# A change to a kernel

A Trainium2 kernel in Tile. Each change is traced through the code before it is run; then its result is given, and at the end why.

## The inputs

From the reference program:

~~~python
D_MODEL = 1024
BATCH = 1
SEQ = 256
DEPTH = 1
MIX_WIDTH = D_MODEL
HEAD_DIM = 64
ATTN_WIDTH = MIX_WIDTH // 2
GMLP_WIDTH = MIX_WIDTH - ATTN_WIDTH
N_ATTN_HEADS = ATTN_WIDTH // HEAD_DIM
N_GMLP_HEADS = GMLP_WIDTH // HEAD_DIM
GMLP_HEAD_DIM = GMLP_WIDTH // N_GMLP_HEADS
IN_PROJ_WIDTH = 3 * ATTN_WIDTH + 2 * GMLP_WIDTH
MOBA_BLOCK = 256
MOBA_TOPK = 3
Q_CHUNK = 32
GMLP_CHUNK = 128
D_FF = 2816
ROPE_THETA = 10000.0
NORM_EPS = 1e-6
N_MOD = 9
NEG_INF = -1e30
_first_inputs = first_inputs
_narrow_inputs = first_inputs
DEPTH_2 = 2
GRID_W = 64
CTX_LEN = 256
RMS_EPS = 1e-6
GN_EPS = 1e-6
NA_HEADS = 8
NA_HEAD_DIM = 64
NA_WIDTH = NA_HEADS * NA_HEAD_DIM
WIN_R = 8
WIN_C = 16
HY_WIDTH = D_MODEL - NA_WIDTH
HY_BANDS = 8
HY_EMB = 1 + 2 * HY_BANDS
HY_ORDER = 64
HY_TARGET = 1e-2
HY_FAST_PCT = 0.3
HY_SLOW_PCT = 1.5
EVEN_IN = 3 * NA_WIDTH + 3 * HY_WIDTH
EVEN_CAT = NA_WIDTH + HY_WIDTH
RET_HEADS = 4
RET_KEY_DIM = D_MODEL // RET_HEADS
RET_VAL_DIM = 2 * RET_KEY_DIM
def setup_inputs(seed=0):
    out = dict(first_inputs(seed))
    for name, value in second_inputs(seed + 1).items():
        if name != "x":
            out[name + "_2"] = value
    return out
def setup_inputs(seed=0):
    import zlib
    import numpy as np
    out = dict(_drawn_inputs(seed))
    spreads = {}
    factors = {'gmlp_ln_g': 3.032,
     'gmlp_ln_b': 2.913,
     'ctx_2': 24.954,
     'c_ctx_2': 15.047,
     'b_mod_2': 8.0,
     'norm_gain_2': 8.0,
     'na_q_gain_2': 64.0,
     'na_k_gain_2': 64.0,
     'na_rpb_2': 64.0,
     'hy_conv_b_2': 8.0,
     'hy_fw1_2': 8.0,
     'hy_fb1_2': 8.0,
     'hy_fw2_2': 7.957,
     'hy_fb2_2': 8.0,
     'hy_fw3_2': 7.97,
     'hy_fb3_2': 8.0,
     'hy_fw4_2': 7.992,
     'hy_freq_2': 8.0,
     'ret_logit_f_2': 43.832,
     'ret_logit_b_2': 43.352,
     'ret_in_2': 6.721,
     'ret_out_2': 6.771}
    for name, (base, spread) in spreads.items():
        noise = np.random.default_rng([zlib.crc32(name.encode()), seed]).standard_normal(out[name].shape)
        drawn = base * np.exp(spread * noise) if base else spread * noise
        out[name] = jnp.asarray(drawn.astype(out[name].dtype))
    for name, factor in factors.items():
        out[name] = (out[name] * factor).astype(out[name].dtype)
    return out
~~~

## The kernel

This version passes the check below. Parts that the changes do not touch are left out, as marked.

~~~python
import math
from contextlib import ExitStack
import numpy as np
import concourse.bass as bass
import concourse.tile as tile
from concourse import mybir
from concourse.masks import make_identity
F32 = mybir.dt.float32
F32R = mybir.dt.float32r
I32 = mybir.dt.int32
AF = mybir.ActivationFunctionType
OP = mybir.AluOpType
AX = mybir.AxisListType.X
P = 128
T = 256
D = 1024
ND = 8
FF = 2816
NF = 22
GROUPS = ((0, 8), (8, 16), (16, 22))
EPS = 1e-6
NEG = -1e30
VECS = (
# ... lines 24 to 30 left out
VOFF = {}
# ... lines 32 to 35 left out
NV = _o
PI_PARTS = []
# ... lines 38 to 44 left out
def _sin_coefs():
    x = np.cos(np.pi * (np.arange(400) + 0.5) / 400) * (math.pi / 2 * 1.01)
    s = x * x
    y = (np.sin(x) / x - 1.0) / s
    return [float(c) for c in np.polynomial.polynomial.polyfit(s, y, 5)]
SIN_C = _sin_coefs()
def trace(tc, A, dbg=None):
    nc = tc.nc
    es = ExitStack()
    vec = nc.vector
    act = nc.scalar
    pe = nc.tensor
    def pool(name, bufs=1, psum=False, stack=es):
        kw = {"space": bass.MemoryType.PSUM} if psum else {}
        return stack.enter_context(tc.tile_pool(name=name, bufs=bufs, **kw))
    def tl(pl, shape, dt, tag, bufs=None):
        kw = {} if bufs is None else {"bufs": bufs}
        return pl.tile(shape, dt, name=tag, tag=tag, **kw)
    def f32(ap):
        return ap.bitcast(F32)
    def dump(name, ap):
        if dbg is not None and name in dbg:
            nc.sync.dma_start(dbg[name], ap)
# ... lines 68 to 70 left out
    tpool = pool("tmp", 3)
    ps_mm = pool("psmm", 6, psum=True)
    ps_sm = pool("pssm", 2, psum=True)
    def bank(shape=None):
        return tl(ps_mm, shape or [P, 512], F32, "mm")
    def sbank(shape=None):
        return tl(ps_sm, shape or [P, 512], F32, "sm")
    vecs = tl(const, [P, NV], F32, "vecs")
    nc.scalar.dma_start(vecs, A["vecs"])
    def V(name, i=0, n=1):
        o, w = VOFF[name]
        return vecs[:, o + i:o + i + n]
# ... lines 83 to 87 left out
    yH = tl(const, [P, ND, 2 * T], F32R, "yH")
    yL = tl(const, [P, ND, 2 * T], F32R, "yL")
    def load_w(src, n):
        raw = tl(wpool, [P, 1024], F32, "wraw", 3)
        nc.sync.dma_start(raw[:, :n], src)
        H = tl(wpool, [P, 1024], F32R, "wH", 3)
        act.copy(H[:, :n], raw[:, :n])
        L = tl(wpool, [P, 1024], F32R, "wL", 3)
        vec.tensor_tensor(L[:, :n], raw[:, :n], f32(H[:, :n]), op=OP.subtract)
        return H, L
    def mm3(ps, aH, aL, bH, bL, start, stop):
        pe.matmul(ps, aH, bH, start=start, stop=False)
        pe.matmul(ps, aH, bL, start=False, stop=False)
        pe.matmul(ps, aL, bH, start=False, stop=stop)
    def split(H, L, x, copy=None):
        (copy or act.copy)(H, x)
        vec.tensor_tensor(L, x, f32(H), op=OP.subtract)
    def rsqrt(x, n, out=None):
        y = out if out is not None else tl(spool, [P, n], F32, f"rs_y{n}")
        t = tl(spool, [P, n], F32, f"rs_t{n}")
        xh = tl(spool, [P, n], F32, f"rs_x{n}")
        vec.tensor_scalar(y.bitcast(I32), x.bitcast(I32), -0.5, float(0x5F3759DF), op0=OP.mult, op1=OP.add)
        vec.tensor_scalar(xh, x, -0.5, None, op0=OP.mult)
        for _ in range(3):
            vec.tensor_tensor(t, y, y, op=OP.mult)
            vec.tensor_tensor(t, t, xh, op=OP.mult)
            vec.scalar_tensor_tensor(y, t, 1.5, y, op0=OP.add, op1=OP.mult)
        return y
    def mean_rsqrt(ps, n, count):
        x = tl(spool, [P, n], F32, f"mr_x{n}")
        vec.tensor_scalar(x, ps, 1.0 / count, EPS, op0=OP.mult, op1=OP.add)
        return rsqrt(x, n)
    mstack = ExitStack()
    mpool = pool("mods", stack=mstack)
    mod = {}
    modA = {}
    crow = {}
    for key in ("1", "l0", "c0", "l1", "c1"):
        mod[key] = tl(const, [P, 72], F32, f"mod_{key}")
        modA[key] = tl(const, [P, 24], F32, f"moda_{key}")
    def row_of(name):
        if name not in crow:
            t = tl(mpool, [P, D], F32, "crow", 2)
            src = A[name]
            nc.sync.dma_start(t, bass.AP(tensor=src.tensor, offset=src.offset, ap=[[0, P], [1, D]]))
            act.activation(t, t, AF.Silu)
            crow[name] = t
        return crow[name]
    units = []
    for ch in range(9):
        for j in range(8):
            units.append(("wada", ch, j, (("1", "c"),)))
    for ch in range(9):
        for j in range(8):
            units.append(("wmod0", ch, j, (("l0", "c_2"), ("c0", "c_ctx_2"))))
    for ch in range(9):
        for j in range(8):
            st = (("l1", "c_2"), ("c1", "c_ctx_2")) if ch < 5 else (("l1", "c_2"),)
            units.append(("wmod1", ch, j, st))
    gains = {"1": [("norm_ffn1", 0), ("norm_mix", 0), ("norm_ffn2", 0)]}
    for i in range(2):
        for k in ("l", "c"):
            gains[f"{k}{i}"] = [("norm_gain", (i * 3 + q) * 8) for q in range(3)]
    bias_of = {"1": "b_ada", "l0": "b_mod0", "c0": "b_mod0", "l1": "b_mod1", "c1": "b_mod1"}
    upos = [0]
    def pump(k):
        for _ in range(k):
            if upos[0] >= len(units):
                return
            src, ch, j, streams = units[upos[0]]
            upos[0] += 1
            raw = tl(mpool, [P, D], F32, "mraw", 3)
            nc.sync.dma_start(raw, A[src][ch * 8 + j])
            for key, c in streams:
                junk = tl(mpool, [P, D], F32, "mjunk", 1)
                vec.scalar_tensor_tensor(junk, raw, 1.0, row_of(c), op0=OP.mult, op1=OP.mult,
                                         accum_out=mod[key][:, ch * 8 + j:ch * 8 + j + 1])
            if j == 7:
                for key, c in streams:
                    m = mod[key][:, ch * 8:ch * 8 + 8]
                    vec.tensor_tensor(m, m, V(bias_of[key], ch * 8, 8), op=OP.add)
                    if ch in (1, 4, 7):
                        gn, go = gains[key][ch // 3]
                        vec.scalar_tensor_tensor(modA[key][:, ch // 3 * 8:ch // 3 * 8 + 8], m, 1.0,
                                                 V(gn, go, 8), op0=OP.add, op1=OP.mult)
                    if ch in (2, 8):
                        vec.tensor_scalar(m, m, 0.5, None, op0=OP.mult)
    def need(key, ch):
        base = {"1": 0, "l0": 72, "c0": 72, "l1": 144, "c1": 144}[key]
        n = base + ch * 8 + 8 - upos[0]
        if n > 0:
            pump(n)
    class Norm:
        def __init__(self, seg):
            self.sl = slice(seg * T, seg * T + T)
            self.acc = None
        def add(self, d):
            x = r[:, d, self.sl]
            if d == 0:
                self.acc = tl(tpool, [P, T], F32, "sqacc", 3)
                act.activation(self.acc, x, AF.Square)
                return
            sq = tl(tpool, [P, T], F32, "sq", 4)
            act.activation(sq, x, AF.Square)
            if d < ND - 1:
                vec.tensor_tensor(self.acc, self.acc, sq, op=OP.add)
            else:
                self.last = sq
        def finish(self):
            ps = sbank([P, 2])
            for tt in range(2):
                c = slice(tt * P, tt * P + P)
                pe.matmul(ps[:, tt:tt + 1], self.acc[:, c], ones1, start=True, stop=False)
                pe.matmul(ps[:, tt:tt + 1], self.last[:, c], ones1, start=False, stop=True)
            rs = mean_rsqrt(ps, 2, D)
            pb = sbank([P, T])
            for tt in range(2):
                pe.matmul(pb[:, tt * P:tt * P + P], rs[:, tt:tt + 1].to_broadcast([P, P]), ident,
                          start=True, stop=True)
            self.rb = pb
        def modulate(self, key, which):
            ch = which * 3
            need(key, ch + 1)
            for d in range(ND):
                a = modA[key][:, which * 8 + d:which * 8 + d + 1]
                sh = mod[key][:, ch * 8 + d:ch * 8 + d + 1]
                hn = tl(tpool, [P, T], F32, "hn", 3)
                vec.tensor_tensor(hn, r[:, d, self.sl], self.rb, op=OP.mult)
                act.activation(yH[:, d, self.sl], hn, AF.Identity, scale=a, bias=sh)
                yf = tl(tpool, [P, T], F32, "yf", 3)
                vec.tensor_scalar(yf, hn, a, sh, op0=OP.mult, op1=OP.add)
                vec.tensor_tensor(yL[:, d, self.sl], yf, f32(yH[:, d, self.sl]), op=OP.subtract)
    def norm_of(seg):
        n = Norm(seg)
        for d in range(ND):
            n.add(d)
        n.finish()
        return n
    def resid_add(ps, d, segs, keys, ch, norms):
        for s in segs:
            sl = slice(s * T, s * T + T)
            g = mod[keys[s]][:, ch * 8 + d:ch * 8 + d + 1]
            o = ps[:, sl] if len(segs) == 2 else ps[:, :T]
            vec.scalar_tensor_tensor(r[:, d, sl], o, g, r[:, d, sl], op0=OP.mult, op1=OP.add)
            if norms is not None:
                norms[s].add(d)
    def ffn(w_gu, w_dn, keys, gate_ch, segs, rate, norms):
        N = T * len(segs)
        joint = len(segs) == 2
        with ExitStack() as st:
            hp = pool("ffn_h", stack=st)
            nslot = 12 if joint else 24
            def up(f):
                pump(rate)
                gH, gL = load_w(A[w_gu][f], D)
                uH, uL = load_w(A[w_gu][NF + f], D)
                if joint:
                    pg = bank()
                    pu = bank()
                else:
                    pb = bank()
                    pg = pb[:, :T]
                    pu = pb[:, T:]
                for ps, H, L in ((pg, gH, gL), (pu, uH, uL)):
                    for k in range(ND):
                        w = slice(k * P, k * P + P)
                        mm3(ps, H[:, w], L[:, w], yH[:, k, :N], yL[:, k, :N], k == 0, k == ND - 1)
                sg = tl(tpool, [P, 512], F32, "sg", 2)
                act.activation(sg[:, :N], pg, AF.Silu)
                h = tl(tpool, [P, 512], F32, "hf", 2)
                vec.tensor_tensor(h[:, :N], sg[:, :N], pu, op=OP.mult)
                hH = tl(hp, [P, N], F32R, "hH", nslot)
                hL = tl(hp, [P, N], F32R, "hL", nslot)
                split(hH, hL, h[:, :N])
                return hH, hL
            def down(ps, d, k0, k1, hs, start, stop):
                H, L = load_w(A[w_dn][d][:, k0 * P:k1 * P], (k1 - k0) * P)
                for k in range(k0, k1):
                    w = slice((k - k0) * P, (k - k0) * P + P)
                    mm3(ps, H[:, w], L[:, w], hs[k][0], hs[k][1], start and k == k0, stop and k == k1 - 1)
            hs = {}
            if joint:
                for gi, (k0, k1) in enumerate(GROUPS):
                    for f in range(k0, k1):
                        hs[f] = up(f)
                    for key in keys:
                        need(key, gate_ch)
                    last = gi == len(GROUPS) - 1
                    for d in range(ND):
                        pump(rate)
                        ps = bank()
                        down(ps, d, k0, k1, hs, True, True)
                        resid_add(ps, d, segs, keys, gate_ch, norms if last else None)
            else:
                for f in range(NF):
                    hs[f] = up(f)
                need(keys[segs[0]], gate_ch)
                for d in range(ND):
                    pump(rate)
                    ps = bank([P, T])
                    for gi, (k0, k1) in enumerate(GROUPS):
                        down(ps, d, k0, k1, hs, gi == 0, gi == len(GROUPS) - 1)
                    resid_add(ps, d, segs, keys, gate_ch, norms)
    def out_proj(w, nk, H_of, L_of, N, segs, keys, ch, norms):
        for s in segs:
            need(keys[s], ch)
        for d in range(ND):
            ps = bank([P, N])
            for k0 in range(0, nk, 8):
                H, L = load_w(A[w][d][:, k0 * P:(k0 + 8) * P], D)
                for k in range(k0, k0 + 8):
                    c = slice((k - k0) * P, (k - k0) * P + P)
                    mm3(ps, H[:, c], L[:, c], H_of(k), L_of(k), k == 0, k == nk - 1)
            resid_add(ps, d, segs, keys, ch, norms)
    def proj_tm(w, n, tiles):
        out = [bank() for _ in tiles]
        for kk in range(4):
            H, L = load_w(A[w][n, kk], D)
            for j in range(2):
                k = 2 * kk + j
                c = slice(j * 512, j * 512 + 512)
                for ps, t in zip(out, tiles):
                    tk = slice(t * P, t * P + P)
                    mm3(ps, yH[:, k, tk], yL[:, k, tk], H[:, c], L[:, c], k == 0, k == ND - 1)
        return out
    def proj_fm(ps, w, n, sl):
        H, L = load_w(A[w][n], D)
        for k in range(ND):
            c = slice(k * P, k * P + P)
            mm3(ps, H[:, c], L[:, c], yH[:, k, sl], yL[:, k, sl], k == 0, k == ND - 1)
    def transpose4(src, out_copy, n=4):
        pt = bank()
        for j in range(n):
            pe.transpose(pt[:, j * P:j * P + P], src(j), ident)
        out_copy(pt[:, :n * P].rearrange("p (n q) -> p n q", n=n))
    fpool_stack = ExitStack()
    specp = pool("spec", stack=fpool_stack)
    specA = tl(specp, [P, 2, 512], F32, "specA")
    specB = tl(specp, [P, 2, 512], F32, "specB")
    specC = tl(specp, [P, 512], F32, "specC")
    def filter_spectrum():
        with ExitStack() as st:
            fp = pool("filt", stack=st)
            fwd = tl(fp, [P, 2, 512], F32, "dft_f")
            nc.sync.dma_start(fwd, A["dft_f"])
# ... lines 333 to 341 left out
            MAGIC = 12582912.0
            for li in range(3):
                K = 32 if li == 0 else 64
# ... lines 345 to 398 left out
            vec.tensor_scalar(m1, V("mask0"), -1.0, 1.0, op0=OP.mult, op1=OP.add)
            vec.tensor_scalar(specC, specA[:, 0, :], V("mask0"), None, op0=OP.mult)
            vec.scalar_tensor_tensor(specC, ps, m1, specC, op0=OP.mult, op1=OP.add)
        dump("d_specA", specA)
        dump("d_specB", specB)
    nc.scalar.dma_start(r[:, :, :T], A["xT"])
    pump(16)
    n0 = norm_of(0)
    n0.modulate("1", 0)
    nc.gpsimd.dma_start(r[:, :, T:], A["ctxT"])
    nm = [Norm(0)]
    ffn("w1_gu", "w1_dn", ["1"], 2, [0], 1, nm)
    dump("d_h1", r[:, :, :T])
    filter_spectrum()
    nm[0].finish()
    nm[0].modulate("1", 1)
    with ExitStack() as st:
        mp = pool("mix1", stack=st)
        wk = pool("mix1w", 3, stack=st)
        cs = tl(mp, [P, 2, 2, 32], F32, "rope")
        nc.gpsimd.dma_start(cs, A["rope1"])
        mask = tl(mp, [P, T], F32, "cmask")
        nc.gpsimd.dma_start(mask, A["cmask"])
# ... lines 422 to 429 left out
        for qi in range(2):
            pump(3)
            out = proj_tm("w_in", qi, (0, 1))
            dstT = tl(mp, [P, 4, T], F32, f"qkT{qi}")
            for tt in range(2):
                pv = out[tt].rearrange("p (h s e) -> p h s e", h=8, s=2)
                x1, x2 = pv[:, :, 0, :], pv[:, :, 1, :]
                c = cs[:, tt, 0, :].rearrange("p (o e) -> p o e", o=1).to_broadcast([P, 8, 32])
                s = cs[:, tt, 1, :].rearrange("p (o e) -> p o e", o=1).to_broadcast([P, 8, 32])
                rot = tl(wk, [P, 8, 2, 32], F32, "rot", 2)
                ta = tl(wk, [P, 8, 32], F32, "rota", 2)
                tb = tl(wk, [P, 8, 32], F32, "rotb", 2)
                vec.tensor_tensor(ta, x1, c, op=OP.mult)
                vec.tensor_tensor(tb, x2, s, op=OP.mult)
                vec.tensor_tensor(rot[:, :, 0, :], ta, tb, op=OP.subtract)
                ta = tl(wk, [P, 8, 32], F32, "rota", 2)
                tb = tl(wk, [P, 8, 32], F32, "rotb", 2)
                vec.tensor_tensor(ta, x2, c, op=OP.mult)
                vec.tensor_tensor(tb, x1, s, op=OP.mult)
                vec.tensor_tensor(rot[:, :, 1, :], ta, tb, op=OP.add)
                rf = rot.rearrange("p h s e -> p (h s e)")
                tk = slice(tt * P, tt * P + P)
# ... lines 452 to 456 left out
        for tt in range(2):
            t = tl(mp, [P, 512], F32, f"v1_{tt}")
            act.copy(t, out[tt])
            vt.append(t)
        def att1(qt):
            nk = (qt + 1) * P
            po = bank()
            rsum = tl(spool, [P, 8], F32, "sm_sum8")
            for h in range(8):
                rows = slice((h % 2) * 64, (h % 2) * 64 + 64)
                ps = bank([P, T])
                pe.matmul(ps[:, :nk], qT[rows, h // 2, qt * P:qt * P + P], kT[rows, h // 2, :nk],
                          start=True, stop=True)
                s = tl(wk, [P, T], F32, "a1s")
                vec.scalar_tensor_tensor(s[:, :nk], ps[:, :nk], 0.125, mask[:, T - nk:], op0=OP.mult, op1=OP.add)
                nmx = tl(spool, [P, 1], F32, "nmx")
                vec.tensor_reduce(nmx, s[:, :nk], AX, OP.max, negate=True)
                act.activation(s[:, :nk], s[:, :nk], AF.Exp, bias=nmx, accum_out=rsum[:, h:h + 1])
                pT = tl(wk, [P, 2, P], F32, "a1pT", 2)
                transpose4(lambda j: s[:, j * P:j * P + P], lambda pt: act.copy(pT[:, :qt + 1, :], pt), qt + 1)
                for kt in range(qt + 1):
                    pe.matmul(po[:, h * 64:h * 64 + 64], pT[:, kt, :], vt[kt][:, h * 64:h * 64 + 64],
                              start=kt == 0, stop=kt == qt)
            rin = tl(spool, [P, 8], F32, "sm_rin8")
            vec.reciprocal(rin, rsum)
            o = tl(mp, [P, 512], F32, "at1", 2)
            vec.tensor_tensor(o.rearrange("p (h e) -> p h e", h=8), po.rearrange("p (h e) -> p h e", h=8),
                              rin.rearrange("p (h o) -> p h o", o=1).to_broadcast([P, 8, 64]), op=OP.mult)
            return o
        def rms_rows(x, row):
            sq = tl(tpool, [P, 512], F32, "sg", 2)
            ss = tl(spool, [P, 1], F32, "rmss")
            act.activation(sq, x, AF.Square, accum_out=ss)
            rs = mean_rsqrt(ss, 1, 512)
            vec.scalar_tensor_tensor(x, x, rs, lnb[:, row, :], op0=OP.mult, op1=OP.mult)
# ... lines 492 to 499 left out
        for tt in range(2):
            t = tl(mp, [P, 512], F32, f"g1_{tt}")
            act.activation(t, gv[tt], AF.Gelu_apprx_tanh)
            gt.append(t)
        merged = []
        ats = [att1(qt) for qt in range(2)]
        for tt in range(2):
            pump(3)
            t = gt[tt]
            st6 = tl(spool, [P, 6], F32, "bn6")
# ... lines 510 to 528 left out
        for tt in range(2):
            rms_rows(ats[tt], 2)
            tk = slice(tt * P, tt * P + P)
            for half, x in ((0, ats[tt]), (1, merged[tt])):
                transpose4(lambda j: x[:, j * P:j * P + P],
                           lambda pt: split(yH[:, half * 4:half * 4 + 4, tk], yL[:, half * 4:half * 4 + 4, tk], pt))
        pump(6)
        nm = [Norm(0)]
        out_proj("w_out", 8, lambda k: yH[:, k, :T], lambda k: yL[:, k, :T], T, [0], ["1"], 5, nm)
    dump("d_h2", r[:, :, :T])
    nm[0].finish()
    nm[0].modulate("1", 2)
    nm = [Norm(0)]
    ffn("w2_gu", "w2_dn", ["1"], 8, [0], 1, nm)
    dump("d_h3r", r[:, :, :T])
    nm[0].finish()
    for d in range(ND):
        vec.scalar_tensor_tensor(r[:, d, :T], r[:, d, :T], V("norm_final", d), nm[0].rb, op0=OP.mult, op1=OP.mult)
    dump("d_x1", r[:, :, :T])
    kk0 = ["l0", "c0"]
    nC = norm_of(1)
    nC.modulate("c0", 0)
    nL = norm_of(0)
    nL.modulate("l0", 0)
    nm = [Norm(0), Norm(1)]
    ffn("fa0_gu", "fa0_dn", kk0, 2, [0, 1], 1, nm)
    dump("d_a0", r)
    nm[0].finish()
    nm[0].modulate("l0", 1)
    nm[1].finish()
    nm[1].modulate("c0", 1)
    with ExitStack() as st:
        mp = pool("mix2", stack=st)
        hyx0 = tl(mp, [P, 4, 512], F32, "hyx0")
        hyz = tl(mp, [P, 4, 512], F32, "hyz")
        with ExitStack() as st2:
            ap_ = pool("att2", stack=st2)
            wk = pool("att2w", 2, stack=st2)
            qkT = [tl(ap_, [P, 4, 512], F32, f"qk2T{i}") for i in range(2)]
# ... lines 568 to 596 left out
            def att2(qt, hb, po):
                lat = qt < 2
                for h in range(hb * 4, hb * 4 + 4):
                    rows = slice((h % 2) * 64, (h % 2) * 64 + 64)
                    qs = qT[rows, h // 2, qt * P:qt * P + P]
                    s = tl(wk, [P, 512], F32, "a2s", 3)
                    if lat:
                        ps = bank()
                        pe.matmul(ps, qs, kT[rows, h // 2, :], start=True, stop=True)
                        bt = tl(tpool, [P, T], F32, "hn", 3)
                        nc.sync.dma_start(bt, A["nabias"][h, qt])
                        vec.scalar_tensor_tensor(s[:, :T], ps[:, :T], 0.125, bt, op0=OP.mult, op1=OP.add)
                        act.activation(s[:, T:], ps[:, T:], AF.Copy, scale=0.125)
                        nk, kts = 512, (0, 1, 2, 3)
                    else:
                        ps = bank([P, T])
                        pe.matmul(ps, qs, kT[rows, h // 2, T:], start=True, stop=True)
# ... lines 614 to 629 left out
            def conv(n, dst):
                pump(1)
                ps = bank()
                proj_fm(ps, "even_hy", n, slice(0, 512))
                act.activation(dst, ps, AF.Identity, scale=V("conv_w1", n), bias=V("conv_b", n))
                d2 = dst.rearrange("p (s t) -> p s t", s=2)
                p2 = ps.rearrange("p (s t) -> p s t", s=2)
                vec.scalar_tensor_tensor(d2[:, :, 1:], p2[:, :, :T - 1], V("conv_w0", n), d2[:, :, 1:],
                                         op0=OP.mult, op1=OP.add)
                vec.scalar_tensor_tensor(d2[:, :, :T - 1], p2[:, :, 1:], V("conv_w2", n), d2[:, :, :T - 1],
                                         op0=OP.mult, op1=OP.add)
# ... lines 641 to 656 left out
        with ExitStack() as st2:
            hp = pool("hy", stack=st2)
            fwd = tl(hp, [P, 2, 512], F32, "dft_f")
            nc.sync.dma_start(fwd, A["dft_f"])
            inv = tl(hp, [P, 4, T], F32, "dft_i")
            nc.sync.dma_start(inv, A["dft_i"])
            pump(8)
            for s in range(2):
                zt = tl(hp, [P, 2, 512], F32, "zt", 2)
                for tt in range(2):
                    tk = slice(s * T + tt * P, s * T + tt * P + P)
                    transpose4(lambda j: hyz[:, j, tk],
                               lambda pt: act.copy(zt[:, tt, :].rearrange("p (n q) -> p n q", n=4), pt))
                Y = tl(hp, [P, 4, 512], F32, "hyY", 2)
# ... lines 671 to 699 left out
        nm = [Norm(0), Norm(1)]
# ... lines 701 to 703 left out
    nm[0].finish()
    nm[0].modulate("l0", 2)
    nm[1].finish()
    nm[1].modulate("c0", 2)
    nm = [Norm(0), Norm(1)]
    ffn("fb0_gu", "fb0_dn", kk0, 8, [0, 1], 1, nm)
    dump("d_b0", r)
    kk1 = ["l1", "c1"]
    nm[0].finish()
    nm[0].modulate("l1", 0)
    nm[1].finish()
    nm[1].modulate("c1", 0)
    nm = [Norm(0), Norm(1)]
    ffn("fa1_gu", "fa1_dn", kk1, 2, [0, 1], 1, nm)
    dump("d_a1", r)
    pump(len(units))
    mstack.close()
    nm[0].finish()
    nm[0].modulate("l1", 1)
    nm[1].finish()
    nm[1].modulate("c1", 1)
    with ExitStack() as st:
# ... lines 726 to 734 left out
        vec.tensor_tensor(ab, ab, lg, op=OP.min)
# ... lines 736 to 738 left out
        vec.tensor_scalar(u, e, 1.0, None, op0=OP.add)
        lu = tl(mp, [P, 8], F32, "lg_l")
        act.activation(lu, u, AF.Ln)
        vec.tensor_scalar(u, u, 1.0, None, op0=OP.subtract)
        z = tl(mp, [P, 8], F32, "lg_z")
        vec.tensor_scalar(z, u, 0.0, None, op0=OP.is_equal)
        vec.tensor_tensor(u, u, z, op=OP.add)
        rc = tl(mp, [P, 8], F32, "lg_r")
        vec.reciprocal(rc, u)
        vec.tensor_tensor(lu, lu, rc, op=OP.mult)
        vec.tensor_tensor(lu, lu, z, op=OP.add)
        vec.tensor_tensor(lu, lu, e, op=OP.mult)
        vec.tensor_scalar(lg, lg, 0.0, None, op0=OP.min)
        vec.tensor_tensor(lg, lg, lu, op=OP.subtract)
        dump("d_lg", lg)
        DL = tl(mp, [P, 4, 384], F32, "decL")
        DC = tl(mp, [P, 4, 384], F32, "decC")
        with ExitStack() as st2:
# ... lines 757 to 759 left out
            for h in range(4):
                for dst, o in ((DL, 0), (DC, 2)):
# ... lines 762 to 768 left out
                    vec.tensor_scalar(dst[:, h, :], dst[:, h, :], 1.0 / 16.0, None, op0=OP.mult)
        wk = pool("retw", 2, stack=st)
        cos, sin = cs[:, 0, :], cs[:, 1, :]
        def rope2(dst, p0, p1):
            ta = tl(tpool, [P, T], F32, "sq", 4)
            tb = tl(tpool, [P, T], F32, "yf", 3)
            vec.tensor_tensor(ta, p0, cos, op=OP.mult)
            vec.tensor_tensor(tb, p1, sin, op=OP.mult)
            vec.tensor_tensor(dst[:, 0, :T], ta, tb, op=OP.subtract)
            ta = tl(tpool, [P, T], F32, "sq", 4)
            tb = tl(tpool, [P, T], F32, "yf", 3)
            vec.tensor_tensor(ta, p0, sin, op=OP.mult)
            vec.tensor_tensor(tb, p1, cos, op=OP.mult)
            vec.tensor_tensor(dst[:, 1, :T], ta, tb, op=OP.add)
        for h in range(4):
            kT = tl(wk, [P, 2, 512], F32, "kT")
# ... lines 785 to 807 left out
            for jt in range(4):
                ps = bank([P, T])
                for j in range(2):
                    pe.matmul(ps, kT[:, j, jt * P:jt * P + P], qT[:, j, :], start=j == 0, stop=j == 1)
                src = DL if jt < 2 else DC
                o = P - (jt % 2) * P
                x = tl(tpool, [P, T], F32, "hn", 3)
                vec.tensor_tensor(x, ps, src[:, h, o:o + T], op=OP.mult)
                a = tl(wk, [P, T], F32R, "rpH", 6)
                b = tl(wk, [P, T], F32R, "rpL", 6)
                split(a, b, x)
                pH.append(a)
                pL.append(b)
# ... lines 821 to 841 left out
                def evac(pt):
                    m = tl(tpool, [P, 512], F32, "hf", 2).rearrange("p (n q) -> p n q", n=4)
                    for j in range(4):
                        vec.tensor_tensor(m[:, j, :], pt[:, j, :], sgs[j][:, ti], op=OP.mult)
                    split(mH[:, 4 * h:4 * h + 4, ti], mL[:, 4 * h:4 * h + 4, ti], m)
                transpose4(lambda j: yn[:, j * P:j * P + P], evac)
        nm = [Norm(0)]
        out_proj("ret_out", 16, lambda k: mH[:, k, :], lambda k: mL[:, k, :], T, [0], kk1, 5, nm)
    dump("d_x1m", r)
    nm[0].finish()
    nm[0].modulate("l1", 2)
    ffn("fb1_gu", "fb1_dn", kk1, 8, [0], 0, None)
    for d in range(0, ND, 2):
        nc.sync.dma_start(A["out"][:, d:d + 2, :], r[:, d:d + 2, :T])
    es.close()
def _fm(v):
    v = np.asarray(v).reshape(-1)
    return v.reshape(-1, P).T
def _ws(w):
    k, n = w.shape
    return w.reshape(k // P, P, n // P, P).transpose(2, 1, 0, 3).reshape(n // P, P, k)
def _wm(w):
    k, n = w.shape
    return w.reshape(k // 256, 2, P, n // 512, 512).transpose(3, 0, 2, 1, 4).reshape(n // 512, k // 256, P, 1024)
def _wt(w):
    k, n = w.shape
    return w.T.reshape(n // P, P, k)
def _constants():
    f = np.float32
    out = {}
    L = T
    t = np.arange(L, dtype=f) * f(1.0 / (L - 1))
    t[-1] = 1.0
    st = np.arange(7, dtype=f) / f(7)
# ... lines 876 to 884 left out
    st = np.arange(512, dtype=np.float64) / 511
# ... lines 886 to 918 left out
def _na_index():
    q = np.arange(T)
    r, c = q // 64, q % 64
    st = np.clip(c - 8, 0, 48)
    dr = r[None, :] - r[:, None] + 7
    dc = c[None, :] - c[:, None] + 15
    inside = (c[None, :] >= st[:, None]) & (c[None, :] < st[:, None] + 16)
    return np.where(inside, dr * 31 + np.clip(dc, 0, 30), 15 * 31)
# ... lines 927 to 945 left out
    for n, src in (("xT", "x"), ("ctxT", "ctx_2")):
# ... lines 947 to 977 left out
def kernel(**inputs):
# ... lines 979 to 982 left out
    for name, a in prepare({k: np.asarray(v) for k, v in inputs.items()}).items():
        arrays[f"in_{name}_dram"] = a
        aps[name] = nc.dram_tensor(f"in_{name}_dram", a.shape, mybir.dt.from_np(a.dtype), kind="ExternalInput").ap()
    aps["out"] = nc.dram_tensor("out_0_dram", (P, ND, T), F32, kind="ExternalOutput").ap()
# ... lines 987 to 992 left out
~~~

## The check

Each version is built for the chip and then run in the instruction-level simulator with its race detector on. The run must end, and the outputs must be finite and agree with the reference within bounds. A version can fail by a data race, a semaphore race, a deadlock, NaN or inf, wrong values, a read of memory that it has not written, or a refusal by the build. The simulator fills memory that was never written with NaN and refuses most reads of bytes that still belong to an earlier tile. Tile gives a tile its slot at its first write; tiles of one tag take their slots in the order in which the code first writes them, while other ready work may be reordered; a deadlock over slots is found when the kernel is built.

## Change 1, to the kernel above

~~~diff
--- before.py
+++ after.py
@@ -127,23 +127,32 @@
         modA[key] = tl(const, [P, 24], F32, f"moda_{key}")
     def row_of(name):
         if name not in crow:
-            t = tl(mpool, [P, D], F32, "crow", 2)
+            t = tl(fillp if name == "c" else mpool, [P, D], F32, f"crow_{name}")
             src = A[name]
             nc.sync.dma_start(t, bass.AP(tensor=src.tensor, offset=src.offset, ap=[[0, P], [1, D]]))
             act.activation(t, t, AF.Silu)
             crow[name] = t
         return crow[name]
     units = []
-    for ch in range(9):
-        for j in range(8):
-            units.append(("wada", ch, j, (("1", "c"),)))
-    for ch in range(9):
-        for j in range(8):
-            units.append(("wmod0", ch, j, (("l0", "c_2"), ("c0", "c_ctx_2"))))
-    for ch in range(9):
-        for j in range(8):
-            st = (("l1", "c_2"), ("c1", "c_ctx_2")) if ch < 5 else (("l1", "c_2"),)
-            units.append(("wmod1", ch, j, st))
+    def chunks(src, streams, *chs):
+        for ch in chs:
+            for j in range(8):
+                units.append((src, ch, j, streams))
+    s1 = (("1", "c"),)
+    s0 = (("l0", "c_2"), ("c0", "c_ctx_2"))
+    sB = (("l1", "c_2"), ("c1", "c_ctx_2"))
+    chunks("wada", s1, 0, 1, 2, 3, 4)
+    chunks("wmod0", s0, 0, 1)
+    chunks("wada", s1, 5, 6, 7)
+    chunks("wmod0", s0, 2)
+    chunks("wada", s1, 8)
+    chunks("wmod0", s0, 3, 4, 5, 6, 7, 8)
+    chunks("wmod1", sB, 0, 1, 2, 3, 4)
+    chunks("wmod1", sB[:1], 5, 6, 7, 8)
+    upto = {}
+    for i, (_, ch, _, streams) in enumerate(units):
+        for key, _ in streams:
+            upto[key, ch] = i + 1
     gains = {"1": [("norm_ffn1", 0), ("norm_mix", 0), ("norm_ffn2", 0)]}
     for i in range(2):
         for k in ("l", "c"):
@@ -172,11 +181,10 @@
                                                  V(gn, go, 8), op0=OP.add, op1=OP.mult)
                     if ch in (2, 8):
                         vec.tensor_scalar(m, m, 0.5, None, op0=OP.mult)
+    def pump_to(n):
+        pump(max(0, int(n) - upos[0]))
     def need(key, ch):
-        base = {"1": 0, "l0": 72, "c0": 72, "l1": 144, "c1": 144}[key]
-        n = base + ch * 8 + 8 - upos[0]
-        if n > 0:
-            pump(n)
+        pump_to(upto[key, ch])
     class Norm:
         def __init__(self, seg):
             self.sl = slice(seg * T, seg * T + T)
@@ -211,12 +219,11 @@
             for d in range(ND):
                 a = modA[key][:, which * 8 + d:which * 8 + d + 1]
                 sh = mod[key][:, ch * 8 + d:ch * 8 + d + 1]
-                hn = tl(tpool, [P, T], F32, "hn", 3)
-                vec.tensor_tensor(hn, r[:, d, self.sl], self.rb, op=OP.mult)
-                act.activation(yH[:, d, self.sl], hn, AF.Identity, scale=a, bias=sh)
-                yf = tl(tpool, [P, T], F32, "yf", 3)
-                vec.tensor_scalar(yf, hn, a, sh, op0=OP.mult, op1=OP.add)
-                vec.tensor_tensor(yL[:, d, self.sl], yf, f32(yH[:, d, self.sl]), op=OP.subtract)
+                u = tl(tpool, [P, T], F32, "hn", 4)
+                vec.scalar_tensor_tensor(u, r[:, d, self.sl], a, self.rb, op0=OP.mult, op1=OP.mult)
+                act.activation(yH[:, d, self.sl], u, AF.Identity, bias=sh)
+                vec.scalar_tensor_tensor(yL[:, d, self.sl], u, sh, f32(yH[:, d, self.sl]),
+                                         op0=OP.add, op1=OP.subtract)
     def norm_of(seg):
         n = Norm(seg)
         for d in range(ND):
@@ -231,63 +238,81 @@
             vec.scalar_tensor_tensor(r[:, d, sl], o, g, r[:, d, sl], op0=OP.mult, op1=OP.add)
             if norms is not None:
                 norms[s].add(d)
-    def ffn(w_gu, w_dn, keys, gate_ch, segs, rate, norms):
+    def ffn_steps(hp, nslot, w_gu, w_dn, keys, gate_ch, segs, norms, grouped):
         N = T * len(segs)
+        ys = slice(segs[0] * T, segs[0] * T + N)
+        def up(f):
+            gH, gL = load_w(A[w_gu][f], D)
+            uH, uL = load_w(A[w_gu][NF + f], D)
+            if N == 512:
+                pg = bank()
+                pu = bank()
+            else:
+                pb = bank()
+                pg = pb[:, :T]
+                pu = pb[:, T:]
+            for ps, H, L in ((pg, gH, gL), (pu, uH, uL)):
+                for k in range(ND):
+                    w = slice(k * P, k * P + P)
+                    mm3(ps, H[:, w], L[:, w], yH[:, k, ys], yL[:, k, ys], k == 0, k == ND - 1)
+            sg = tl(tpool, [P, 512], F32, "sg", 2)
+            act.activation(sg[:, :N], pg, AF.Silu)
+            h = tl(tpool, [P, 512], F32, "hf", 2)
+            vec.tensor_tensor(h[:, :N], sg[:, :N], pu, op=OP.mult)
+            hH = tl(hp, [P, N], F32R, "hH", nslot)
+            hL = tl(hp, [P, N], F32R, "hL", nslot)
+            split(hH, hL, h[:, :N])
+            return hH, hL
+        def down(ps, d, k0, k1, hs, start, stop):
+            H, L = load_w(A[w_dn][d][:, k0 * P:k1 * P], (k1 - k0) * P)
+            for k in range(k0, k1):
+                w = slice((k - k0) * P, (k - k0) * P + P)
+                mm3(ps, H[:, w], L[:, w], hs[k][0], hs[k][1], start and k == k0, stop and k == k1 - 1)
+        hs = {}
+        if grouped:
+            for gi, (k0, k1) in enumerate(GROUPS):
+                for f in range(k0, k1):
+                    hs[f] = up(f)
+                    yield
+                for s in segs:
+                    need(keys[s], gate_ch)
+                for d in range(ND):
+                    ps = bank([P, N])
+                    down(ps, d, k0, k1, hs, True, True)
+                    resid_add(ps, d, segs, keys, gate_ch, norms if gi == len(GROUPS) - 1 else None)
+                    yield
+        else:
+            for f in range(NF):
+                hs[f] = up(f)
+                yield
+            for s in segs:
+                need(keys[s], gate_ch)
+            for d in range(ND):
+                ps = bank([P, N])
+                for gi, (k0, k1) in enumerate(GROUPS):
+                    down(ps, d, k0, k1, hs, gi == 0, gi == len(GROUPS) - 1)
+                resid_add(ps, d, segs, keys, gate_ch, norms)
+                yield
+    def ffn(w_gu, w_dn, keys, gate_ch, segs, to, norms, filler=None, rate=0.0):
         joint = len(segs) == 2
         with ExitStack() as st:
             hp = pool("ffn_h", stack=st)
-            nslot = 12 if joint else 24
-            def up(f):
-                pump(rate)
-                gH, gL = load_w(A[w_gu][f], D)
-                uH, uL = load_w(A[w_gu][NF + f], D)
-                if joint:
-                    pg = bank()
-                    pu = bank()
-                else:
-                    pb = bank()
-                    pg = pb[:, :T]
-                    pu = pb[:, T:]
-                for ps, H, L in ((pg, gH, gL), (pu, uH, uL)):
-                    for k in range(ND):
-                        w = slice(k * P, k * P + P)
-                        mm3(ps, H[:, w], L[:, w], yH[:, k, :N], yL[:, k, :N], k == 0, k == ND - 1)
-                sg = tl(tpool, [P, 512], F32, "sg", 2)
-                act.activation(sg[:, :N], pg, AF.Silu)
-                h = tl(tpool, [P, 512], F32, "hf", 2)
-                vec.tensor_tensor(h[:, :N], sg[:, :N], pu, op=OP.mult)
-                hH = tl(hp, [P, N], F32R, "hH", nslot)
-                hL = tl(hp, [P, N], F32R, "hL", nslot)
-                split(hH, hL, h[:, :N])
-                return hH, hL
-            def down(ps, d, k0, k1, hs, start, stop):
-                H, L = load_w(A[w_dn][d][:, k0 * P:k1 * P], (k1 - k0) * P)
-                for k in range(k0, k1):
-                    w = slice((k - k0) * P, (k - k0) * P + P)
-                    mm3(ps, H[:, w], L[:, w], hs[k][0], hs[k][1], start and k == k0, stop and k == k1 - 1)
-            hs = {}
-            if joint:
-                for gi, (k0, k1) in enumerate(GROUPS):
-                    for f in range(k0, k1):
-                        hs[f] = up(f)
-                    for key in keys:
-                        need(key, gate_ch)
-                    last = gi == len(GROUPS) - 1
-                    for d in range(ND):
-                        pump(rate)
-                        ps = bank()
-                        down(ps, d, k0, k1, hs, True, True)
-                        resid_add(ps, d, segs, keys, gate_ch, norms if last else None)
-            else:
-                for f in range(NF):
-                    hs[f] = up(f)
-                need(keys[segs[0]], gate_ch)
-                for d in range(ND):
-                    pump(rate)
-                    ps = bank([P, T])
-                    for gi, (k0, k1) in enumerate(GROUPS):
-                        down(ps, d, k0, k1, hs, gi == 0, gi == len(GROUPS) - 1)
-                    resid_add(ps, d, segs, keys, gate_ch, norms)
+            steps = ffn_steps(hp, 12 if joint else 24, w_gu, w_dn, keys, gate_ch, segs, norms, joint)
+            n = NF + ND * (len(GROUPS) if joint else 1)
+            first = upos[0]
+            owed = 0.0
+            for i in range(n):
+                pump_to(first + (to - first) * (i + 1) / n)
+                next(steps)
+                owed += rate
+                while filler is not None and owed >= 1.0:
+                    owed -= 1.0
+                    next(filler, None)
+            for _ in steps:
+                pass
+    def run(gen, n):
+        for _ in range(n):
+            next(gen, None)
     def out_proj(w, nk, H_of, L_of, N, segs, keys, ch, norms):
         for s in segs:
             need(keys[s], ch)
@@ -320,11 +345,6 @@
         for j in range(n):
             pe.transpose(pt[:, j * P:j * P + P], src(j), ident)
         out_copy(pt[:, :n * P].rearrange("p (n q) -> p n q", n=n))
-    fpool_stack = ExitStack()
-    specp = pool("spec", stack=fpool_stack)
-    specA = tl(specp, [P, 2, 512], F32, "specA")
-    specB = tl(specp, [P, 2, 512], F32, "specB")
-    specC = tl(specp, [P, 512], F32, "specC")
     def filter_spectrum():
         with ExitStack() as st:
             fp = pool("filt", stack=st)
@@ -401,17 +421,24 @@
             vec.scalar_tensor_tensor(specC, ps, m1, specC, op0=OP.mult, op1=OP.add)
         dump("d_specA", specA)
         dump("d_specB", specB)
+    fstack = ExitStack()
+    fillp = pool("fill_h", stack=fstack)
     nc.scalar.dma_start(r[:, :, :T], A["xT"])
     pump(16)
     n0 = norm_of(0)
     n0.modulate("1", 0)
     nc.gpsimd.dma_start(r[:, :, T:], A["ctxT"])
+    kk0 = ["l0", "c0"]
+    nmC = [None, Norm(1)]
+    fill = ffn_steps(fillp, 10, "fa0_gu", "fa0_dn", kk0, 2, [1], nmC, True)
     nm = [Norm(0)]
-    ffn("w1_gu", "w1_dn", ["1"], 2, [0], 1, nm)
+    ffn("w1_gu", "w1_dn", ["1"], 2, [0], upto["c0", 1], nm)
     dump("d_h1", r[:, :, :T])
-    filter_spectrum()
     nm[0].finish()
     nm[0].modulate("1", 1)
+    nC = norm_of(1)
+    nC.modulate("c0", 0)
+    run(fill, 2)
     with ExitStack() as st:
         mp = pool("mix1", stack=st)
         wk = pool("mix1w", 3, stack=st)
@@ -430,6 +457,7 @@
         for qi in range(2):
             pump(3)
             out = proj_tm("w_in", qi, (0, 1))
+            run(fill, 1)
             dstT = tl(mp, [P, 4, T], F32, f"qkT{qi}")
             for tt in range(2):
                 pv = out[tt].rearrange("p (h s e) -> p h s e", h=8, s=2)
@@ -437,13 +465,13 @@
                 c = cs[:, tt, 0, :].rearrange("p (o e) -> p o e", o=1).to_broadcast([P, 8, 32])
                 s = cs[:, tt, 1, :].rearrange("p (o e) -> p o e", o=1).to_broadcast([P, 8, 32])
                 rot = tl(wk, [P, 8, 2, 32], F32, "rot", 2)
-                ta = tl(wk, [P, 8, 32], F32, "rota", 2)
-                tb = tl(wk, [P, 8, 32], F32, "rotb", 2)
+                ta = tl(tpool, [P, T], F32, "sq", 4).rearrange("p (h e) -> p h e", h=8)
+                tb = tl(tpool, [P, T], F32, "sq", 4).rearrange("p (h e) -> p h e", h=8)
                 vec.tensor_tensor(ta, x1, c, op=OP.mult)
                 vec.tensor_tensor(tb, x2, s, op=OP.mult)
                 vec.tensor_tensor(rot[:, :, 0, :], ta, tb, op=OP.subtract)
-                ta = tl(wk, [P, 8, 32], F32, "rota", 2)
-                tb = tl(wk, [P, 8, 32], F32, "rotb", 2)
+                ta = tl(tpool, [P, T], F32, "sq", 4).rearrange("p (h e) -> p h e", h=8)
+                tb = tl(tpool, [P, T], F32, "sq", 4).rearrange("p (h e) -> p h e", h=8)
                 vec.tensor_tensor(ta, x2, c, op=OP.mult)
                 vec.tensor_tensor(tb, x1, s, op=OP.mult)
                 vec.tensor_tensor(rot[:, :, 1, :], ta, tb, op=OP.add)
@@ -502,7 +530,10 @@
             act.activation(t, gv[tt], AF.Gelu_apprx_tanh)
             gt.append(t)
         merged = []
-        ats = [att1(qt) for qt in range(2)]
+        ats = []
+        for qt in range(2):
+            ats.append(att1(qt))
+            run(fill, 2)
         for tt in range(2):
             pump(3)
             t = gt[tt]
@@ -532,32 +563,40 @@
             for half, x in ((0, ats[tt]), (1, merged[tt])):
                 transpose4(lambda j: x[:, j * P:j * P + P],
                            lambda pt: split(yH[:, half * 4:half * 4 + 4, tk], yL[:, half * 4:half * 4 + 4, tk], pt))
-        pump(6)
+        pump_to(upto["1", 7])
+        run(fill, 2)
         nm = [Norm(0)]
         out_proj("w_out", 8, lambda k: yH[:, k, :T], lambda k: yL[:, k, :T], T, [0], ["1"], 5, nm)
     dump("d_h2", r[:, :, :T])
     nm[0].finish()
     nm[0].modulate("1", 2)
+    run(fill, 2)
     nm = [Norm(0)]
-    ffn("w2_gu", "w2_dn", ["1"], 8, [0], 1, nm)
+    ffn("w2_gu", "w2_dn", ["1"], 8, [0], upto["1", 8], nm, fill, 0.9)
     dump("d_h3r", r[:, :, :T])
     nm[0].finish()
     for d in range(ND):
         vec.scalar_tensor_tensor(r[:, d, :T], r[:, d, :T], V("norm_final", d), nm[0].rb, op0=OP.mult, op1=OP.mult)
     dump("d_x1", r[:, :, :T])
-    kk0 = ["l0", "c0"]
-    nC = norm_of(1)
-    nC.modulate("c0", 0)
     nL = norm_of(0)
     nL.modulate("l0", 0)
-    nm = [Norm(0), Norm(1)]
-    ffn("fa0_gu", "fa0_dn", kk0, 2, [0, 1], 1, nm)
+    run(fill, 100)
+    fstack.close()
+    nm = [Norm(0)]
+    ffn("fa0_gu", "fa0_dn", kk0, 2, [0], upto["l0", 4], nm)
     dump("d_a0", r)
+    nm.append(nmC[1])
+    nm[1].finish()
+    nm[1].modulate("c0", 1)
     nm[0].finish()
     nm[0].modulate("l0", 1)
-    nm[1].finish()
-    nm[1].modulate("c0", 1)
+    fpool_stack = ExitStack()
+    specp = pool("spec", stack=fpool_stack)
+    specA = tl(specp, [P, 2, 512], F32, "specA")
+    specB = tl(specp, [P, 2, 512], F32, "specB")
+    specC = tl(specp, [P, 512], F32, "specC")
     with ExitStack() as st:
+        filter_spectrum()
         mp = pool("mix2", stack=st)
         hyx0 = tl(mp, [P, 4, 512], F32, "hyx0")
         hyz = tl(mp, [P, 4, 512], F32, "hyz")
@@ -603,8 +642,8 @@
                     if lat:
                         ps = bank()
                         pe.matmul(ps, qs, kT[rows, h // 2, :], start=True, stop=True)
-                        bt = tl(tpool, [P, T], F32, "hn", 3)
-                        nc.sync.dma_start(bt, A["nabias"][h, qt])
+                        bt = tl(tpool, [P, T], F32, "hn", 4)
+                        nc.gpsimd.dma_start(bt, A["nabias"][h, qt])
                         vec.scalar_tensor_tensor(s[:, :T], ps[:, :T], 0.125, bt, op0=OP.mult, op1=OP.add)
                         act.activation(s[:, T:], ps[:, T:], AF.Copy, scale=0.125)
                         nk, kts = 512, (0, 1, 2, 3)
@@ -660,7 +699,7 @@
             nc.sync.dma_start(fwd, A["dft_f"])
             inv = tl(hp, [P, 4, T], F32, "dft_i")
             nc.sync.dma_start(inv, A["dft_i"])
-            pump(8)
+            pump_to(upto["c0", 7])
             for s in range(2):
                 zt = tl(hp, [P, 2, 512], F32, "zt", 2)
                 for tt in range(2):
@@ -706,7 +745,7 @@
     nm[1].finish()
     nm[1].modulate("c0", 2)
     nm = [Norm(0), Norm(1)]
-    ffn("fb0_gu", "fb0_dn", kk0, 8, [0, 1], 1, nm)
+    ffn("fb0_gu", "fb0_dn", kk0, 8, [0, 1], upto["c1", 2], nm)
     dump("d_b0", r)
     kk1 = ["l1", "c1"]
     nm[0].finish()
@@ -714,7 +753,7 @@
     nm[1].finish()
     nm[1].modulate("c1", 0)
     nm = [Norm(0), Norm(1)]
-    ffn("fa1_gu", "fa1_dn", kk1, 2, [0, 1], 1, nm)
+    ffn("fa1_gu", "fa1_dn", kk1, 2, [0, 1], len(units), nm)
     dump("d_a1", r)
     pump(len(units))
     mstack.close()
@@ -771,12 +810,12 @@
         cos, sin = cs[:, 0, :], cs[:, 1, :]
         def rope2(dst, p0, p1):
             ta = tl(tpool, [P, T], F32, "sq", 4)
-            tb = tl(tpool, [P, T], F32, "yf", 3)
+            tb = tl(tpool, [P, T], F32, "yf", 2)
             vec.tensor_tensor(ta, p0, cos, op=OP.mult)
             vec.tensor_tensor(tb, p1, sin, op=OP.mult)
             vec.tensor_tensor(dst[:, 0, :T], ta, tb, op=OP.subtract)
             ta = tl(tpool, [P, T], F32, "sq", 4)
-            tb = tl(tpool, [P, T], F32, "yf", 3)
+            tb = tl(tpool, [P, T], F32, "yf", 2)
             vec.tensor_tensor(ta, p0, sin, op=OP.mult)
             vec.tensor_tensor(tb, p1, cos, op=OP.mult)
             vec.tensor_tensor(dst[:, 1, :T], ta, tb, op=OP.add)
@@ -811,7 +850,7 @@
                     pe.matmul(ps, kT[:, j, jt * P:jt * P + P], qT[:, j, :], start=j == 0, stop=j == 1)
                 src = DL if jt < 2 else DC
                 o = P - (jt % 2) * P
-                x = tl(tpool, [P, T], F32, "hn", 3)
+                x = tl(tpool, [P, T], F32, "hn", 4)
                 vec.tensor_tensor(x, ps, src[:, h, o:o + T], op=OP.mult)
                 a = tl(wk, [P, T], F32R, "rpH", 6)
                 b = tl(wk, [P, T], F32R, "rpL", 6)
@@ -850,7 +889,7 @@
     dump("d_x1m", r)
     nm[0].finish()
     nm[0].modulate("l1", 2)
-    ffn("fb1_gu", "fb1_dn", kk1, 8, [0], 0, None)
+    ffn("fb1_gu", "fb1_dn", kk1, 8, [0], len(units), None)
     for d in range(0, ND, 2):
         nc.sync.dma_start(A["out"][:, d:d + 2, :], r[:, d:d + 2, :T])
     es.close()
~~~

### Trace

1. Hunks in order.
 - `row_of`: tag `crow_{name}`; "c" goes in `fillp`, the others in `mpool`.
 - `units` are reordered, with an `upto` table; `need` goes through `pump_to`.
 - `modulate`: two fused vector ops; tag `hn` 3→4, `yf` gone from here.
 - `ffn` becomes the generator `ffn_steps` plus a driver that can interleave a filler.
 - The `spec` pool is opened later; `fillp` is opened before the first pump.
 - The context half of fa0 becomes the filler `fill` (10 slots, `nmC`), run between steps of mix1 and w2. `fa0` proper covers segment 0 only.
 - The rope temporaries move to tag `sq`.
 - `filter_spectrum()` moves to the head of mix2.
 - The `nabias` DMA moves to gpsimd; `yf` is 3→2 in `rope2`; the pump targets change.

2. `fillp` is named inside `row_of` before it is assigned. The first call is in `pump(16)`, which follows `fillp = pool("fill_h", stack=fstack)`, so the closure finds it. After `fstack.close()`, does anything read crow "c"? Only `wada` units do. Unit counts: wada 0-4 → 40, wmod0 0-1 → 56, wada 5-7 → 80, wmod0 2 → 88, wada 8 → 96. The w2 call has `to = upto["1", 8]` = 96 and its gate runs `need("1", 8)`, so all 72 wada units are traced before the close.

3. Are mods written before they are read? 
 - w1 starts at 16 and goes to 56. `modulate("1", 1)` needs ("1",4)=40, and `modulate("c0", 0)` needs ("c0",1)=56. 
 - `out_proj` needs ("1",5)=64; `pump_to(upto["1", 7])` gives 80. 
 - The fill's gate needs ("c0",2)=88, which it pumps itself. 
 - fa0 goes to ("l0",4)=112; fb0's gate needs 144 and `to` is ("c1",2)=168; fa1 goes to 216.
 
 Is a missing key asked for? c1 exists for chunks 0-4. `modulate("c1", 1)` asks for 4, and the chunk 5 and 8 calls with `kk1` have `segs` [0], with `for s in segs: need(keys[s], gate_ch)`. No KeyError. After `mstack.close()` `upos` equals 216, so every later pump takes zero trips.

4. `pump_to(first + (to - first) * (i + 1) / n)`: if a gate has pumped ahead, `max(0, ...)` stops a negative count. At i=n-1 the quotient is exact. Yields: joint 22+24=46 and `n` = 22+8·3 = 46; single 22+8=30 and `n`=30. `next(steps)` never meets StopIteration.

5. Fill schedule: 46 steps (8 up, 8 down, 8 up, 8 down, 6 up, 8 down). Runs: 2 after nC, 1+1 in the qi loop, 2+2 after `att1`, 2 before `out_proj`, 2 after the third modulate: 12. w2 adds about 27 (30·0.9), so 39 or one less; `run(fill, 100)` takes the rest. Step 9, the first down, falls in the run before `out_proj`, where 80 units are pumped and `need` brings 88.

6. Does anything overwrite the fill's operand? It reads `yH[:, k, ys]` with `ys` = 256..511. `nC.modulate("c0", 0)` writes these before the first step. Until the last fill step, the printed writers are `modulate("1", ...)`, the mix1 `split` with `tk` inside 0..255, and `nL.modulate("l0", 0)`: all segment 0. `nmC`'s `modulate("c0", 1)` comes after the fill has ended. Residual: `o` is `ps[:, :T]` of a [128,256] tile, and `g` is `mod["c0"]`; `norms[1]` is a Norm(1). The names match.

7. Slots for the fill's h tiles: 10 of each tag. Group one takes 8; group two's third up needs a release that follows group one's last down, which is earlier in the program. No cycle. The driver's non-joint pool has 24 for 22.

8. PSUM `mm`, 6 slots: `out = proj_tm(...)` holds 2 while `run(fill, 1)` takes one (pg and pu share it). 3 ≤ 6. After `att1` its `po` has been consumed by `o`. `sm`, 2 slots: each finish takes ps and pb; ps is released by `mean_rsqrt`, and the modulates of one norm end before the next finish. At `nm[0].finish()` the `rb` is read by the norm_final loop before `nL`.

9. Could held norms block `sqacc` (3) or `sq` (4)? `nmC` holds one `sqacc` from about fill step 39 and one `sq` from step 46, until `nm[1].finish()`. Around it, w2's norm holds one, then `nL`, then fa0's norm: at most three in rotation (nmC, nL, fa0) and nL's is freed at its finish. `sq`: nmC.last and fa0's last, two of four. The qi rope takes two, then two more; no norm is unfinished there, since `nm[0].finish()` and `norm_of(1)` precede mix1. `rope2` holds one `yf` at a time, and 2 suffice.

10. Shape of the rope temporaries: [128,256] rearranged to [128,8,32], the same as x1. Their four ops write all 256 columns before reading them.

11. `modulate` operands: `scalar_tensor_tensor(u, r, a, self.rb)` has one PSUM tensor, `rb`; the Trainium skill's PSUM page allows VectorE at most one tensor input from PSUM and does not count pointer scalars. yH is u+sh rounded to F32R; yL is (u+sh) minus that rounded value. Algebra: r·a·rb + sh equals the old form within rounding. The second op has both inputs in SBUF, starting at partition 0.

12. `nabias` from gpsimd: fp32 to fp32 into SBUF; the DMA page lists no bar on plain copies there. Its reader waits through Tile's tracking of `bt`.

13. Stack order: mstack, then fstack with ffn_h or mix1 above it, closed before fstack; then spec, then mix2 above spec. `filter_spectrum` opens and closes its own pool before mix2's, and spec is filled before the hy section reads it. Where `fpool_stack` closes is in a left-out part.

14. Space at w1, the heaviest printed point, in bytes per partition: r (taken as [8,512]) with yH and yL 49152; weights 36864; tmp 3072+4096+4096+2048+4096+4096=21504; mpool 12288+4096+8192=24576; fillp 20480+4096=24576; ffn_h 49152. Sum 205824. Mods 5·384=1920 → 207744. About 208 KiB is available, so about 5,100 remain for vecs, the identity and the small pool. The vector names printed come to some 360 columns, about 1.5 KiB, and the identity is 512, which leaves roughly 3 KiB. The sizes of spool and mix1 are partly left out, so the exact total cannot be formed. This is the thin margin. Mix2 and later gain nothing: fillp is closed, spec is the same 10 KiB, and `hn` +1 KiB cancels `yf` −1 KiB.

15. PSUM accumulation in the fill: pg's chain ends before pu's `start` in the same bank; the start clears bits, not data, per the PSUM page, so pg's sums survive.

16. Weighing: no printed line shows a race, a cycle or a stale read. The riskiest new access is the fill's long-lived read of yH columns 256..511 across mix1 and w2, closed by the segment slices (`self.sl`, `tk`) that confine every other writer to 0..255. The remaining risk is SBUF space. The forecast is a pass.

Verdict before the run: it passes the check (chance of passing: 79 in 100).

### Result

The version passed the check.

## Why change 1 passed

A near version deadlocked:

~~~text
DeadlockException: Deadlock detected!
Tile crow_1605 (needed by I-1606, InstDMACopy from kernel.py::132) is waiting for a slot of tag 'crow' (without tag= or offset=, a tile's tag is its name) of pool 'mods' (bufs=2); all of that tag's slots are held by crow_102, crow_1600.
Tile mraw_1759 (needed by I-1760, InstDMACopy from kernel.py::169) is waiting for a slot of tag 'mraw' (without tag= or offset=, a tile's tag is its name) of pool 'mods' (bufs=3); all of that tag's slots are held by mraw_1597, mraw_1678, mraw_1753.
[cut]
~~~

From that version to this one:

~~~diff
--- before.py
+++ after.py
@@ -128,5 +128,5 @@
     def row_of(name):
         if name not in crow:
-            t = tl(mpool, [P, D], F32, "crow", 2)
+            t = tl(fillp if name == "c" else mpool, [P, D], F32, f"crow_{name}")
             src = A[name]
             nc.sync.dma_start(t, bass.AP(tensor=src.tensor, offset=src.offset, ap=[[0, P], [1, D]]))
@@ -422,4 +422,6 @@
         dump("d_specA", specA)
         dump("d_specB", specB)
+    fstack = ExitStack()
+    fillp = pool("fill_h", stack=fstack)
     nc.scalar.dma_start(r[:, :, :T], A["xT"])
     pump(16)
@@ -428,6 +430,4 @@
     nc.gpsimd.dma_start(r[:, :, T:], A["ctxT"])
     kk0 = ["l0", "c0"]
-    fstack = ExitStack()
-    fillp = pool("fill_h", stack=fstack)
     nmC = [None, Norm(1)]
     fill = ffn_steps(fillp, 10, "fa0_gu", "fa0_dn", kk0, 2, [1], nmC, True)
@@ -466,11 +466,11 @@
                 s = cs[:, tt, 1, :].rearrange("p (o e) -> p o e", o=1).to_broadcast([P, 8, 32])
                 rot = tl(wk, [P, 8, 2, 32], F32, "rot", 2)
-                ta = tl(wk, [P, 8, 32], F32, "rota", 2)
-                tb = tl(wk, [P, 8, 32], F32, "rotb", 2)
+                ta = tl(tpool, [P, T], F32, "sq", 4).rearrange("p (h e) -> p h e", h=8)
+                tb = tl(tpool, [P, T], F32, "sq", 4).rearrange("p (h e) -> p h e", h=8)
                 vec.tensor_tensor(ta, x1, c, op=OP.mult)
                 vec.tensor_tensor(tb, x2, s, op=OP.mult)
                 vec.tensor_tensor(rot[:, :, 0, :], ta, tb, op=OP.subtract)
-                ta = tl(wk, [P, 8, 32], F32, "rota", 2)
-                tb = tl(wk, [P, 8, 32], F32, "rotb", 2)
+                ta = tl(tpool, [P, T], F32, "sq", 4).rearrange("p (h e) -> p h e", h=8)
+                tb = tl(tpool, [P, T], F32, "sq", 4).rearrange("p (h e) -> p h e", h=8)
                 vec.tensor_tensor(ta, x2, c, op=OP.mult)
                 vec.tensor_tensor(tb, x1, s, op=OP.mult)
~~~

The unit list now mixes sources: chunks 0 and 1 of `wmod0` (rows "c_2", "c_ctx_2") come before chunks 5 to 8 of `wada` (row "c"). `row_of` caches each row under `if name not in crow`, so row "c" stays live until its last `wada` reader, and three rows live together.

The line that carries this is `t = tl(fillp if name == "c" else mpool, [P, D], F32, f"crow_{name}")`: one tag per row, so no row waits for another's slot. Since "c" sits in `fillp`, that pool had to open before `pump(16)`, and `fstack.close()` comes after all `wada` units.

The near version had `"crow", 2`. Its message shows `crow_1605` waiting while `crow_102` and `crow_1600` hold both slots; likely these are "c_ctx_2", "c" and "c_2". The first `wmod0` unit cannot finish, so its `mraw` stays held. `mraw_1759` waits behind three held `mraw` slots, and the `wada` units that would free "c" need later slots of that tag. The rule (first writes of a tag go in code order, a slot frees after its last reader) comes from the stated build behaviour and the message.

In the earlier passing kernel the same two-slot line was safe because all 72 `wada` units came first.

On a chip. No chip run of this version is shown, and a pass in the simulator leaves that open.

The trace in hindsight. The forecast was right. Step 2 came nearest to deciding it: `fillp` exists at the first `row_of` call, and all 72 `wada` units precede the close at 96 units. No step asks how many rows live at once (three) or why the tag changed; slot waits were tested for the h tiles, PSUM, `sqacc`, `sq` and `yf`, not for `crow`. Step 16 named the yH columns as riskiest, where the near run broke at the row slots.

Recounted: 216 units, 46 and 30 steps, 12 fill steps before w2, 205824 + 1920 = 207744 bytes, about 5,100 left. Step 14 guesses the vector columns and, like 13, rests on left-out lines; the result settles that the build found space.

To carry over. When a reordered work list interleaves users of cached tiles that share one tag, count how many cached tiles are live at once against the tag's slots, and check whether the readers that would free one stand behind another full tag.
